# A change to a kernel

A Trainium2 kernel in Tile. Each change is traced through the code before it is run; then its result is given, and at the end why.

## The inputs

From the reference program:

~~~python
D_MODEL = 1024
BATCH = 1
SEQ = 256
DEPTH = 2
N_EVEN = (DEPTH + 1) // 2
N_ODD = DEPTH // 2
HEAD_DIM = 64
ATT_HEADS = D_MODEL // (2 * HEAD_DIM)
ATT_WIDTH = ATT_HEADS * HEAD_DIM
ROPE_DIM = HEAD_DIM // 4
ROPE_THETA = 500000.0
DILATED_BRANCHES = ((128, 1), (512, 4), (2048, 16))
ATT_BLOCK = 128
NEG_INF = -1e30
SSM_WIDTH = D_MODEL - ATT_WIDTH
SSM_GROUP = 16
SSM_GROUPS = SSM_WIDTH // SSM_GROUP
SSM_STATE = 64
EVEN_IN = 3 * ATT_WIDTH + SSM_WIDTH
LRU_WIDTH = D_MODEL
LRU_BLOCKS = 4
LRU_BLOCK_DIM = LRU_WIDTH // LRU_BLOCKS
CONV_WIDTH = 4
RG_C = 8.0
FFN_HIDDEN = -(-8 * D_MODEL // (3 * 256)) * 256
NORM_EPS = 1e-6
GRID_W = 64
ROPE_THETA_2 = 10000.0
Q_BLOCK = 128
EPS = 1e-6
N_MIXERS = 2
N_MEM = 256
MEM_HEADS = 4
MEM_HEAD_DIM = 128
MEM_W = MEM_HEADS * MEM_HEAD_DIM
MLA_HEADS = 8
MLA_Q_RANK = 384
MLA_KV_RANK = 256
MLA_NOPE = 128
MLA_ROPE = 64
MLA_V = 128
MLA_IN_W = MLA_Q_RANK + MLA_KV_RANK + MLA_ROPE
GQA_HEADS = 8
GQA_KV_HEADS = 2
GQA_HEAD_DIM = 128
def setup_inputs(seed=0):
    out = dict(first_inputs(seed))
    for name, value in second_inputs(seed + 1).items():
        if name != "x":
            out[name + "_2"] = value
    return out
def setup_inputs(seed=0):
    import zlib
    import numpy as np
    out = dict(_drawn_inputs(seed))
    spreads = {}
    factors = {'s5_a_re': 8.0,
     'rg_conv_b': 2.902,
     'rg_b_r': 8.0,
     'rg_b_i': 8.0,
     'mem_norm_2': 8.0,
     'norm_mix_2': 6.133,
     'memq_norm_2': 8.0,
     'memk_norm_2': 8.0,
     'mla_q_a_norm_2': 8.0,
     'mla_kv_a_norm_2': 8.0,
     'mla_q_norm_2': 8.0,
     'mla_k_norm_2': 8.0,
     'gqa_q_norm_2': 8.0,
     'gqa_k_norm_2': 8.0}
    for name, (base, spread) in spreads.items():
        noise = np.random.default_rng([zlib.crc32(name.encode()), seed]).standard_normal(out[name].shape)
        drawn = base * np.exp(spread * noise) if base else spread * noise
        out[name] = __import__('jax').numpy.asarray(drawn.astype(out[name].dtype))
    for name, factor in factors.items():
        out[name] = (out[name] * factor).astype(out[name].dtype)
    return out
~~~

## The kernel

This version passes the check below. Parts that the changes do not touch are left out, as marked.

~~~python
import math
from contextlib import ExitStack, contextmanager
import concourse.bass as bass
import concourse.tile as tile
from concourse import mybir
from concourse._compat import with_exitstack
from concourse.masks import make_identity
F32 = mybir.dt.float32
F32R = mybir.dt.float32r
I32 = mybir.dt.int32
AF = mybir.ActivationFunctionType
ALU = mybir.AluOpType
AX = mybir.AxisListType
PSUM = bass.MemoryType.PSUM
P = 128
D = 1024
KD = D // P
FF = 2816
EPS = 1e-6
HALVES = (0, 1)
# ... lines 21 to 35 left out
COLS = {}
# ... lines 37 to 51 left out
class Operand:
    def __init__(self, net, K):
        self.net, self.K = net, K
# ... lines 55 to 59 left out
    def span(self, h, k, n=1):
        q, at = self.quad(k), (k % 4) * P
        return q[:, 0, h, at : at + n * P], q[:, 1, h, at : at + n * P]
# ... lines 63 to 65 left out
class Net:
    def __init__(self, ctx, tc, ins, plan):
# ... lines 68 to 73 stand in the diff
        self.wsp = e(tc.tile_pool(name="wsp", bufs=6))
        self.bigs = e(tc.tile_pool(name="bigs", bufs=10))
        self.slots = e(tc.tile_pool(name="slots", bufs=13))
        self.keep = e(tc.tile_pool(name="keep", bufs=4))
# ... lines 78 to 86 left out
    def slot(self, dt=F32):
        return self.slots.tile([P, 512], dt, name=self.name("s"), tag="slot")
    def big(self, dt=F32):
        return self.bigs.tile([P, 2048], dt, name=self.name("b"), tag="big")
# ... lines 91 to 93 left out
    def bank(self):
        return self.mm.tile([P, 512], F32, name=self.name("pm"), tag="pm")
    def tbank(self):
        return self.tr.tile([P, 512], F32, name=self.name("pt"), tag="pt")
    def junkt(self):
        return self.junk.tile([P, 512], F32, name=self.name("j"), tag="j")
    def col(self, name, i=0, n=1):
        at, _ = COLS[name]
        return self.cpk[:, at + i : at + i + n]
# ... lines 103 to 106 left out
    def add(self, out, a, b):
        return self.tt(out, a, b, ALU.add)
    def sub(self, out, a, b):
        return self.tt(out, a, b, ALU.subtract)
    def ts(self, out, a, s1, op0, s2=None, op1=None):
        if op1 is None:
            return self.nc.vector.tensor_scalar(out=out, in0=a, scalar1=s1, scalar2=None, op0=op0)
        return self.nc.vector.tensor_scalar(out=out, in0=a, scalar1=s1, scalar2=s2, op0=op0, op1=op1)
    def stt(self, out, a, s, b, op0, op1):
        return self.nc.vector.scalar_tensor_tensor(out=out, in0=a, scalar=s, in1=b, op0=op0, op1=op1)
    def act(self, out, a, func=AF.Copy, **kw):
        if func == AF.Copy and not isinstance(kw.get("scale", 1.0), float):
            func = AF.Identity
# ... lines 120 to 127 stand in the diff
        while i < len(specs):
            group, n = [], 0
            while i < len(specs) and n + specs[i][3] - specs[i][2] <= 1024:
                w = specs[i][3] - specs[i][2]
                group.append((n, w, specs[i]))
                n += w
                i += 1
            raw = self.wraw.tile([P, 1024], F32, name=self.name("wr"), tag="wr")
            src = self.ins["wall"][self.wall_at : self.wall_at + P * n]
            self.nc.sync.dma_start(out=raw[:, :n], in_=src.rearrange("(p f) -> p f", p=P))
            self.plan.append((self.wall_at, n, [g[2] for g in group]))
            self.wall_at += P * n
            hi = self.wsp.tile([P, 1024], F32R, name=self.name("wh"), tag="wh")
            lo = self.wsp.tile([P, 1024], F32R, name=self.name("wl"), tag="wl")
            self.act(hi[:, :n], raw[:, :n])
            self.sub(lo[:, :n], raw[:, :n], hi[:, :n].bitcast(F32))
            out += [(hi[:, at : at + w], lo[:, at : at + w]) for at, w, _ in group]
        return out
    def mm3(self, out, xs, ws, first, last):
        (xh, xl), (wh, wl) = xs, ws
# ... lines 148 to 161 stand in the diff
        self.ts(za.bitcast(I32), si, -1, ALU.mult, RSQRT_SEED, ALU.add)
        z, y = za, zb
        for _ in range(3):
            if n == 1:
                self.stt(e, z, w, z, ALU.mult, ALU.mult)
# ... lines 167 to 172 left out
    def sumsq(self, src, width, scale=None):
        parts = []
        for a in src:
            s = self.sm()
            self.act(self.junkt()[:, : a.shape[1]], a, AF.Square, scale=math.sqrt(0.5 / width), accum_out=s)
            parts.append(s)
        w = self.sm()
        if len(parts) == 1:
            self.ts(w, parts[0], 0.5 * EPS, ALU.add)
# ... lines 182 to 194 stand in the diff
            self.act(hi, src[:, : n * P])
            self.sub(lo, src[:, : n * P], hi.bitcast(F32))
        else:
            for i in range(n):
                s = slice(i * P, (i + 1) * P)
                self.act(hi[:, s], src[:, s], scale=gains[i])
                self.stt(lo[:, s], src[:, s], gains[i], hi[:, s].bitcast(F32), ALU.mult, ALU.subtract)
    def gains(self, name):
        return [self.col(name, i) for i in range(COLS[name][1])]
    def residual(self, X, h, ps, post, gains, last=False):
        x = self.x[h]
        halfs = [x[:, 0:512], x[:, 512:1024]]
        if post is not None:
            w = self.sumsq(ps, D)
            mg = []
            for c in (0, 1):
                m = self.slot()
# ... lines 212 to 227 stand in the diff
        for c in (0, 1):
            t = self.slot()
            self.nc.sync.dma_start(out=t, in_=self.ins["gpost"][i, :, c * 512 : (c + 1) * 512])
            tiles.append(t)
        return tiles
    def ffn(self, X, r, gate, up, g_at, u_at, down, post, gains, last=False):
        nc = self.nc
        HT = Operand(self, FF // P)
        for c0 in range(0, FF, 512):
            c1 = min(c0 + 512, FF)
            n = c1 - c0
            if n == 512:
                wg = self.weights([(gate, k * P, g_at + c0, g_at + c1) for k in range(KD)])
                wu = self.weights([(up, k * P, u_at + c0, u_at + c1) for k in range(KD)])
            else:
                both = self.weights(
                    [s for k in range(KD) for s in ((gate, k * P, g_at + c0, g_at + c1), (up, k * P, u_at + c0, u_at + c1))]
# ... lines 245 to 260 stand in the diff
            ks = range(k0, min(k0 + 2, KF - tail))
            ws = self.weights([(down, k * P, c * 512, c * 512 + 512) for k in ks for c in (0, 1)])
            for i, k in enumerate(ks):
                for h in HALVES:
                    for c in (0, 1):
                        self.mm3(acc[h][c], HT.span(h, k), ws[2 * i + c], k == 0, False)
        ks = range(KF - tail, KF)
        ws = self.weights([(down, k * P, c * 512, c * 512 + 512) for k in ks for c in (0, 1)])
        X, R = Operand(self, KD), [None, None]
        for h in HALVES:
            for i, k in enumerate(ks):
                for c in (0, 1):
# ... lines 273 to 279 stand in the diff
        def sink(h, ps):
            acc[h].append(ps)
# ... lines 282 to 288 stand in the diff
        self.ts(tmp, tmp, ROUND, ALU.subtract)
        for c in (TWO_PI_1, TWO_PI_2, TWO_PI_3):
            self.stt(ang, tmp, -c, ang, ALU.mult, ALU.add)
        self.ts(ang, ang, SIN_MAX, ALU.min, -SIN_MAX, ALU.max)
        self.act(sin, ang, AF.Sin)
# ... lines 294 to 315 stand in the diff
            for h in HALVES:
                job[0](s3[:, h], h)
            scale = job[1]
            m, l, rl = self.sm(2), self.sm(2), self.sm(2)
            self.nc.vector.tensor_reduce(out=m, in_=s3, axis=AX.X, op=ALU.max)
            if isinstance(scale, float):
                self.ts(m, m, -scale, ALU.mult)
            else:
                for h in HALVES:
                    self.stt(m[:, h : h + 1], m[:, h : h + 1], -1.0, scale[h], ALU.mult, ALU.mult)
            p3 = self.slot().rearrange("p (h k) -> p h k", h=2)
            for h in HALVES:
                self.act(
                    p3[:, h], s3[:, h], AF.Exp, bias=m[:, h : h + 1],
                    scale=scale if isinstance(scale, float) else scale[h], accum_out=l[:, h : h + 1],
                )
# ... lines 332 to 342 stand in the diff
            hi, lo = (t.rearrange("p (a q) -> p a q", a=2) for t in Y.span(h, k, 2))
            self.act(hi, v[:, :, h], scale=scale)
            if scale == 1.0:
                self.sub(lo, v[:, :, h], hi.bitcast(F32))
            else:
# ... lines 348 to 357 stand in the diff
        v = t.rearrange("p (n d) -> p n d", n=nh)
        self.mul(v, v, f.unsqueeze(2).to_broadcast([P, nh, dh]))
    def memory_kv(self, i):
        X, R = self.memory_operand()
        KT = [self.keep.tile([P, 512], F32, name=self.name("mk"), tag="mk") for _ in range(2)]
        V = [self.keep.tile([P, 512], F32, name=self.name("mk"), tag="mk") for _ in range(2)]
        def k_sink(h, ps):
            ke = self.slot()
# ... lines 366 to 380 stand in the diff
        self.linear(X, f"w_mem_kv{i}", 512, 1024, v_sink)
        return KT, V
    def q_mem_sink(self, i, r, state):
        state["q"], state["s"] = [None, None], [None, None]
        def sink(h, ps):
            qe = self.slot()
            self.act(qe, ps, scale=r[h])
            rs = self.rsqrt(self.head_sumsq(qe, 4, 128), 4)
# ... lines 389 to 409 stand in the diff
        tmp, out = self.slot(), self.slot()
        n = nh * dh
        v = t[:, :n].rearrange("p (n d) -> p n d", n=nh)
        o = out[:, :n].rearrange("p (n d) -> p n d", n=nh)
        self.mul(o, v, C.unsqueeze(1).to_broadcast([P, nh, dh]))
# ... lines 415 to 427 left out
        X = Operand(self, KD)
# ... lines 429 to 434 left out
    def memory_operand(self):
        X, R = self.first_operand("memT", "mem_norm"), []
        for h in HALVES:
            rows = [self.slot() for _ in range(2)]
# ... lines 439 to 442 left out
    def s5_setup(self):
# ... lines 444 to 453 left out
        self.act(rho4, xr, AF.Exp, scale=4.0)
        s1, c1, tmp, tmp2 = cst(), cst(), cst(), cst()
# ... lines 456 to 491 left out
        src = {n: sb[:, i * 512 : (i + 1) * 512] for i, n in enumerate(("b_re", "b_im", "c_re", "c_im"))}
        def wide(outr, outi, x, f):
            p1, p2 = self.slot(), self.slot()
# ... lines 495 to 520 left out
        for r, a in enumerate((a1, a2, a3, a4)):
            p1, p2 = self.slot(), self.slot()
# ... lines 523 to 550 left out
        while m < 64:
            sub = m // 32 + 1
# ... lines 553 to 572 left out
    def s5_states(self, U2):
        H = []
        v = lambda t: t.rearrange("p (b j) -> p b j", b=8)
        for g in (0, 1):
# ... lines 577 to 589 left out
            G = []
# ... lines 591 to 609 left out
    def s5_out(self, U2, H, Y):
        ytm = [self.slot(), self.slot()]
        for g in (0, 1):
            ps = self.bank()
            for b in range(8):
# ... lines 615 to 619 left out
                self.mmul(o, self.CA[1][:, w], H[g][1][:, j], False, True)
            y2 = self.slot()
            self.act(y2, ps, AF.Gelu_apprx_tanh)
            for h in HALVES:
                t = self.slot()
                self.nc.vector.tensor_copy(t[:, 0:256].rearrange("p (b j) -> p b j", b=8), y2.rearrange("p (b j) -> p b j", b=8)[:, :, h * 32 : h * 32 + 32])
                self.nc.vector.transpose(ytm[h][:, g * 256 : (g + 1) * 256], t[:, 0:256])
# ... lines 627 to 635 stand in the diff
                    pt[:, g * 256 : (g + 1) * 256].rearrange("p (k q) -> p k q", k=2),
                )
        for g in (0, 1):
            self.heads_out(YS, 2 * g, yf[g])
        ws = self.weights([("w_glu", k * P, 0, 512) for k in range(4)])
        for g in (0, 1):
            ps = self.bank()
            for m in (0, 1):
# ... lines 644 to 649 stand in the diff
                    self.mmul(o, wh[:, w], yl, False, False)
                    self.mmul(o, wl[:, w], yh, False, k == 3)
            th = self.slot()
            self.act(th, ps, AF.Tanh, scale=0.5)
            self.stt(th, th, 1.0, yf[g], ALU.add, ALU.mult)
            self.heads_out(Y, 4 + 2 * g, th, 0.5)
# ... lines 656 to 668 left out
    def even_mixer(self, X, R):
# ... lines 670 to 679 left out
        bias = self.const.tile([P, 512], F32, name="dil_bias")
# ... lines 681 to 691 left out
        self.linear(X, "ev_w_in", 1536, 2048, u_sink)
        self.s5_setup()
# ... lines 694 to 716 stand in the diff
        self.linear(X, "ev_w_in", 0, 512, q_sink)
# ... lines 718 to 724 stand in the diff
    def dilated_attention(self, qT, kT, vz, bias, Y):
        nc = self.nc
        def soft(ps, nh, nk, b):
            p = self.slot()
            p3 = p.rearrange("p (n k) -> p n k", n=nh)
            m, l, rl = self.sm(nh), self.sm(nh), self.sm(nh)
            self.add(p3, ps.rearrange("p (n k) -> p n k", n=nh), b.unsqueeze(1).to_broadcast([P, nh, nk]))
            nc.vector.tensor_reduce(out=m, in_=p3, axis=AX.X, op=ALU.max)
            self.ts(m, m, -1.0, ALU.mult)
            for n in range(nh):
                self.act(p3[:, n], p3[:, n], AF.Exp, bias=m[:, n : n + 1], accum_out=l[:, n : n + 1])
            nc.vector.reciprocal(rl, l)
# ... lines 737 to 742 stand in the diff
            rows = slice(e * 64, e * 64 + 64)
            for i in range(4):
                self.mmul(
                    ps[:, i * P : (i + 1) * P], qT[0][rows, i * P : (i + 1) * P],
                    kT[i // 2][rows, (i % 2) * 256 : (i % 2) * 256 + P], True, True,
                )
            p0.append(soft(ps, 4, P, bias[:, 0:P]))
        for g in (0, 1):
            po = self.bank()
            for e in (0, 1):
                ps = self.bank()
                rows = slice(e * 64, e * 64 + 64)
                for j in (0, 1):
                    self.mmul(
                        ps[:, j * 256 : (j + 1) * 256], qT[1][rows, (2 * g + j) * P : (2 * g + j + 1) * P],
                        kT[g][rows, j * 256 : (j + 1) * 256], True, True,
# ... lines 759 to 776 stand in the diff
        m4, hbr, hbi, e, s, s2 = (self.const.tile([P, 8], F32, name=n) for n in ("m4", "hbr", "hbi", "lru_e", "lru_s", "lru_s2"))
        self.stt(e, lam, -1.0, lam, ALU.mult, ALU.max)
        self.act(e, e, AF.Exp, scale=-1.0)
        self.ts(s, e, 2.0, ALU.add)
# ... lines 781 to 789 left out
        self.ts(s, s, 4.0, ALU.mult)
        self.stt(m4, e, -8.0, s, ALU.mult, ALU.add)
        self.ts(hbr, self.col("b_r", 0, 8), 0.5, ALU.mult)
        self.ts(hbi, self.col("b_i", 0, 8), 0.5, ALU.mult)
        v8 = lambda t: t.rearrange("p (k t) -> p k t", k=8)
        xb, xc = v8(self.big()), v8(self.big())
        def x_sink(c):
# ... lines 797 to 830 stand in the diff
                for m in (0, 1):
                    o = ps[:, m * 256 : (m + 1) * 256]
                    w = slice(q * 256 + m * P, q * 256 + (m + 1) * P)
                    for k in (0, 1):
                        wh, wl = ws[k]
                        xh, xl = v8(XH)[:, 2 * b + k], v8(XL)[:, 2 * b + k]
                        self.mmul(o, wh[:, w], xh, k == 0, False)
                        self.mmul(o, wh[:, w], xl, False, False)
# ... lines 839 to 844 stand in the diff
            self.ts(la[:, n], ta[:, n], 1.0, ALU.add, m4[:, n : n + 1], ALU.mult)
        for n in range(8):
# ... lines 847 to 851 left out
        for n in range(0, 8, 2):
            s = slice(n, n + 2)
            self.stt(ti[:, s], ti[:, s], 1.0, xc[:, s], ALU.add, ALU.mult)
            self.stt(la[:, s], ta[:, s], 1.0, la[:, s], ALU.add, ALU.mult)
# ... lines 856 to 867 stand in the diff
                        y[:, i * P : (i + 1) * P].rearrange("p (r j) -> p r j", r=4),
                        pt[:, i * P : (i + 1) * P].rearrange("p (r j) -> p r j", r=4),
                        hs[:, 4 * c + i, h * P : (h + 1) * P].rearrange("p (j r) -> p r j", r=4),
                    )
                self.parts(Y, h, 4 * c, y, 4)
        return self.project_out(Y, "od_w_out", 2, "ffn_pre1")
    def rope_tables(self, src, dim, nq):
# ... lines 875 to 887 left out
    def mla_layer(self, X, R):
        tabs = self.rope_tables("rope64", 64, 8)
        CQ, CKV = Operand(self, 3), Operand(self, 2)
        rq, rkv = [None, None], [None, None]
        kpT = self.slot()
        Y = Operand(self, 12)
# ... lines 894 to 900 left out
        kv_latent = latent(CKV, rkv, 2, "kv_a")
        def kv_sink(h, ps):
# ... lines 903 to 905 left out
            rs = self.rsqrt(self.sumsq([z[:, 0:64]], 64), 1)
# ... lines 907 to 915 stand in the diff
        self.linear(X, "mla_w_in", 704, 1216, self.q_mem_sink(0, R, mem))
        qT, kT, V = self.big(), self.big(), self.big()
# ... lines 918 to 963 stand in the diff
        qT, kT, V = self.big(), self.slot(), self.slot()
        head = lambda T, n: T.rearrange("p (n t) -> p n t", n=n)
        qs = [[None, None], [None, None]]
        def kv_sink(h, ps):
            t = self.slot()
            self.act(t[:, 0:256], ps[:, 0:256], scale=R[h])
# ... lines 970 to 979 stand in the diff
                self.act(t, ps, scale=R[h])
                rs, sc = self.rsqrt(self.head_sumsq(t, 4, 128), 4), self.sm(4)
# ... lines 982 to 991 stand in the diff
        for c in (0, 1):
            self.linear(X, "gqa_w_in", c * 512, c * 512 + 512, q_sink(c))
        self.linear(X, "gqa_w_in", 1536, 2048, self.q_mem_sink(1, R, mem))
# ... lines 995 to 1005 stand in the diff
        c = self.const
# ... lines 1007 to 1010 left out
        self.x = [c.tile([P, D], F32, name=f"x{h}") for h in HALVES]
        for h in HALVES:
            nc.sync.dma_start(out=self.x[h], in_=ins["x"][h])
        X = self.first_operand("xT", "mix_pre0")
        R = [self.rsqrt(self.sumsq([self.x[h][:, 0:512], self.x[h][:, 512:1024]], D), 1) for h in HALVES]
        X, R = self.even_mixer(X, R)
        self.dump("x_a", X, R)
        X, R = self.ffn(X, R, "gate0", "up0", 0, 0, "down0", 1, "mix_pre1")
        self.dump("x_b", X, R)
        X, R = self.odd_mixer(X, R)
        self.dump("x_c", X, R)
        X, R = self.ffn(X, R, "gate1", "up1", 0, 0, "down1", 3, "mix2_0")
        self.dump("x_d", X, R)
        X, R = self.mla_layer(X, R)
        self.dump("x_e", X, R)
        X, R = self.ffn(X, R, "gu2_0", "gu2_0", 0, FF, "down2_0", None, "mix2_1")
        self.dump("x_f", X, R)
        X, R = self.gqa_layer(X, R)
# ... lines 1029 to 1056 left out
def _shape_constants(order):
# ... lines 1058 to 1063 left out
    bias = np.zeros((P, 512), np.float32)
# ... lines 1065 to 1084 left out
    for name, shape in _INS.items():
# ... lines 1086 to 1094 left out
def _arrays(a, plan):
    import numpy as np
    order = _token_order()
    bias, inv, axial = _shape_constants(order)
# ... lines 1099 to 1124 left out
    for at, n, group in plan:
        dst = wall[at : at + P * n].reshape(P, n)
        o = 0
        for m, r0, c0, c1 in group:
# ... lines 1129 to 1165 left out
    mem = a["mem_2"][0]
# ... lines 1167 to 1170 left out
    post = np.stack([a["norm_mix_post"][0], a["norm_ffn_post"][0], a["norm_mix_post"][1], a["norm_ffn_post"][1]])
# ... lines 1172 to 1188 left out
    for dim, gq, gk in (
        (64, a["mla_q_norm_2"][0, 128:], a["mla_k_norm_2"][0, 128:]),
        (128, a["gqa_q_norm_2"][0], a["gqa_k_norm_2"][0]),
    ):
        cos, sin = axial[dim]
        rows = [cos[:P], sin[:P], cos[P:], sin[P:]]
# ... lines 1195 to 1198 left out
~~~

## The check

Each version is built for the chip and then run in the instruction-level simulator with its race detector on. The run must end, and the outputs must be finite and agree with the reference within bounds. A version can fail by a data race, a semaphore race, a deadlock, NaN or inf, wrong values, a read of memory that it has not written, or a refusal by the build. The simulator fills memory that was never written with NaN and refuses most reads of bytes that still belong to an earlier tile. Tile gives a tile its slot at its first write; tiles of one tag take their slots in the order in which the code first writes them, while other ready work may be reordered; a deadlock over slots is found when the kernel is built.

## Change 1, to the kernel above

~~~diff
--- before.py
+++ after.py
@@ -68,6 +68,9 @@
         self.tc, self.nc, self.ins, self.plan = tc, tc.nc, ins, plan
         self.n = 0
         self.wall_at = 0
+        self.pe_time = 0.0
+        self.pending = []
+        self.running = False
         e = ctx.enter_context
         self.const = e(tc.tile_pool(name="const", bufs=1))
         self.wraw = e(tc.tile_pool(name="wraw", bufs=5))
@@ -120,8 +123,38 @@
         return self.nc.scalar.activation(out, a, func, **kw)
     def mmul(self, out, lhsT, rhs, start, stop):
         self.nc.tensor.matmul(out, lhsT, rhs, start=start, stop=stop)
+        n = 1
+        for d in rhs.shape[1:]:
+            n *= d
+        self.pe_time += max(n, 256) / 2400.0 if rhs.dtype == F32R else n / 600.0
     def transpose(self, out, a):
         self.nc.tensor.transpose(out, a, self.ident)
+        self.pe_time += 0.107
+    def later(self, delay, fn, writes=()):
+        self.pending.append((self.pe_time + delay, fn, set(writes)))
+    def poll(self, due=None):
+        if self.running:
+            return
+        now = self.pe_time if due is None else due
+        ready = [x for x in self.pending if x[0] <= now]
+        if ready:
+            self.pending = [x for x in self.pending if x[0] > now]
+            self.emit(sorted(ready, key=lambda x: x[0]))
+    def emit(self, items):
+        was, self.running = self.running, True
+        for _, fn, _ in items:
+            fn()
+        self.running = was
+    def need(self, *keys):
+        keys = set(keys)
+        while any(x[2] & keys for x in self.pending):
+            last = max(i for i, x in enumerate(self.pending) if x[2] & keys)
+            items, self.pending = self.pending[: last + 1], self.pending[last + 1 :]
+            self.emit(items)
+    def flush(self):
+        while self.pending:
+            items, self.pending = self.pending, []
+            self.emit(items)
     def weights(self, specs):
         out = []
         i = 0
@@ -148,14 +181,21 @@
         self.mmul(out, xh, wh, first, False)
         self.mmul(out, xh, wl, False, False)
         self.mmul(out, xl, wh, False, last)
-    def linear(self, X, mat, c0, c1, sink, halves=HALVES, row0=0):
-        K = X.K
-        ws = self.weights([(mat, row0 + k * P, c0, c1) for k in range(K)])
-        for h in halves:
-            ps = self.bank()[:, : c1 - c0]
-            for k in range(K):
-                self.mm3(ps, X.span(h, k), ws[k], k == 0, k == K - 1)
-            sink(h, ps)
+        self.poll()
+    def group(self, X, h, ws, n, order=None):
+        order = list(range(X.K)) if order is None else order
+        ps = None
+        for k in order:
+            self.need((X, h, k))
+            if ps is None:
+                ps = self.bank()[:, :n]
+            self.mm3(ps, X.span(h, k), ws[k], k == order[0], k == order[-1])
+        return ps
+    def linear(self, X, mat, c0, c1, sink, order=None):
+        order = list(range(X.K)) if order is None else order
+        ws = dict(zip(order, self.weights([(mat, k * P, c0, c1) for k in order])))
+        for h in HALVES:
+            sink(h, self.group(X, h, ws, c1 - c0, order))
     def rsqrt(self, w, n):
         si, za, zb, e = self.sm(n, I32), self.sm(n), self.sm(n), self.sm(n)
         self.ts(si, w.bitcast(I32), 1, ALU.logical_shift_right)
@@ -182,13 +222,19 @@
         else:
             self.ts(w, parts[0], parts[1], ALU.add, 0.5 * EPS, ALU.add)
         return w
-    def to_features(self, X, h, k0, slices, gains=None):
+    def to_features(self, X, h, k0, slices, gains=None, delay=2.0):
         for g in range(0, len(slices), 4):
-            part = slices[g : g + 4]
-            ps = self.tbank()
-            for i, a in enumerate(part):
-                self.transpose(ps[:, i * P : (i + 1) * P], a)
-            self.parts(X, h, k0 + g, ps, len(part), None if gains is None else gains[g : g + 4])
+            def go(g=g, part=slices[g : g + 4]):
+                ps = self.tbank()
+                for i, a in enumerate(part):
+                    self.transpose(ps[:, i * P : (i + 1) * P], a)
+                self.parts(X, h, k0 + g, ps, len(part), None if gains is None else gains[g : g + 4])
+            self.later(delay + 0.1 * g, go, [(X, h, k0 + k) for k in range(g, min(g + 4, len(slices)))])
+    def transpose4(self, slices):
+        pt = self.tbank()
+        for i, a in enumerate(slices):
+            self.transpose(pt[:, i * P : (i + 1) * P], a)
+        return pt
     def parts(self, X, h, k, src, n, gains=None):
         hi, lo = X.span(h, k, n)
         if gains is None:
@@ -212,16 +258,18 @@
                 self.mul(m, ps[c], post[c])
                 mg.append(m)
             r = self.rsqrt(w, 1)
+            delay = 6.0
             for c in (0, 1):
                 self.stt(halfs[c], mg[c], r, halfs[c], ALU.mult, ALU.add)
         else:
+            delay = 2.0
             for c in (0, 1):
                 self.add(halfs[c], ps[c], halfs[c])
         if last:
             for c in (0, 1):
                 self.nc.sync.dma_start(out=self.ins["out"][h, :, c * 512 : (c + 1) * 512], in_=halfs[c])
             return None
-        self.to_features(X, h, 0, [x[:, k * P : (k + 1) * P] for k in range(KD)], self.gains(gains))
+        self.to_features(X, h, 0, [x[:, k * P : (k + 1) * P] for k in range(KD)], self.gains(gains), delay)
         return self.rsqrt(self.sumsq(halfs, D), 1)
     def load_post(self, i):
         tiles = []
@@ -245,16 +293,14 @@
                 )
                 wg, wu = both[0::2], both[1::2]
             for h in HALVES:
-                G, U = self.bank()[:, :n], self.bank()[:, :n]
-                for ps, ws in ((G, wg), (U, wu)):
-                    for k in range(KD):
-                        self.mm3(ps, X.span(h, k), ws[k], k == 0, k == KD - 1)
+                G, U = self.group(X, h, wg, n), self.group(X, h, wu, n)
                 s, t = self.slot(), self.slot()
                 self.act(s[:, :n], G, AF.Silu, scale=r[h])
                 self.stt(t[:, :n], U, r[h], s[:, :n], ALU.mult, ALU.mult)
                 self.to_features(HT, h, c0 // P, [t[:, i * P : (i + 1) * P] for i in range(n // P)])
         gp = None if post is None else self.load_post(post)
         KF = FF // P
+        self.flush()
         acc = {h: [self.bank(), self.bank()] for h in HALVES}
         tail = 6
         for k0 in range(0, KF - tail, 2):
@@ -273,7 +319,7 @@
                     self.mm3(acc[h][c], HT.span(h, k), ws[2 * i + c], False, k == KF - 1)
             R[h] = self.residual(X, h, acc[h], gp, gains, last)
         return X, R
-    def project_out(self, Y, mat, post, gains):
+    def project_out(self, Y, mat, post, gains, order=None):
         gp = None if post is None else self.load_post(post)
         acc = {h: [] for h in HALVES}
         X, R = Operand(self, KD), [None, None]
@@ -282,7 +328,7 @@
             if len(acc[h]) == 2:
                 R[h] = self.residual(X, h, acc[h], gp, gains)
         for c in (0, 1):
-            self.linear(Y, mat, c * 512, c * 512 + 512, sink)
+            self.linear(Y, mat, c * 512, c * 512 + 512, sink, order)
         return X, R
     def sincos(self, ang, sin, cos, tmp):
         self.ts(tmp, ang, 1.0 / (2.0 * math.pi), ALU.mult, ROUND, ALU.add)
@@ -294,22 +340,21 @@
         self.stt(tmp, ang, -1.0, ang, ALU.mult, ALU.max)
         self.ts(tmp, tmp, -1.0, ALU.mult, 0.5 * math.pi, ALU.add)
         self.act(cos, tmp, AF.Sin)
-    def attention(self, jobs, depth=2):
-        late, po = [], [None]
+    def attention(self, jobs, Y):
+        po = [None]
         def finish(i, p3, job):
             if i % 2 == 0:
                 po[0] = self.bank()
             out = po[0][:, (i % 2) * 256 : (i % 2 + 1) * 256]
-            pt = self.tbank()
-            for kt in (0, 1):
-                for h in HALVES:
-                    self.transpose(pt[:, (kt * 2 + h) * P : (kt * 2 + h + 1) * P], p3[:, h, kt * P : (kt + 1) * P])
+            pt = self.transpose4([p3[:, h, kt * P : (kt + 1) * P] for kt in (0, 1) for h in HALVES])
             pT = self.slot()
             self.act(pT, pt)
-            for kt in (0, 1):
-                self.mmul(out, job[2](kt), pT[:, kt * 256 : (kt + 1) * 256], kt == 0, kt == 1)
-            if i % 2:
-                job[3](po[0])
+            def values():
+                for kt in (0, 1):
+                    self.mmul(out, job[2](kt), pT[:, kt * 256 : (kt + 1) * 256], kt == 0, kt == 1)
+                if i % 2:
+                    self.heads_out(Y, job[3] - 1, po[0])
+            self.later(0.8, values, [(Y, h, job[3] - j) for h in HALVES for j in range(i % 2 + 1)])
         for i, job in enumerate(jobs):
             ps = self.bank()
             s3 = ps.rearrange("p (h k) -> p h k", h=2)
@@ -332,11 +377,8 @@
             self.nc.vector.reciprocal(rl, l)
             for h in HALVES:
                 self.ts(p3[:, h], p3[:, h], rl[:, h : h + 1], ALU.mult)
-            late.append((i, p3, job))
-            if len(late) > depth:
-                finish(*late.pop(0))
-        for x in late:
-            finish(*x)
+            self.later(3.0, lambda i=i, p3=p3, job=job: finish(i, p3, job), [(Y, h, job[3] - j) for h in HALVES for j in range(i % 2 + 1)])
+            self.poll()
     def heads_out(self, Y, k, src, scale=1.0):
         v = src.rearrange("p (a h q) -> p a h q", a=2, h=2)
         for h in HALVES:
@@ -348,10 +390,14 @@
                 self.stt(lo, v[:, :, h], scale, hi.bitcast(F32), ALU.mult, ALU.subtract)
     def head_sumsq(self, src, nh, dh):
         sq, w = self.junkt(), self.sm(nh)
-        self.act(sq[:, : nh * dh], src, AF.Square, scale=math.sqrt(0.5 / dh))
-        self.nc.vector.tensor_reduce(
-            out=w, in_=sq[:, : nh * dh].rearrange("p (n d) -> p n d", n=nh), axis=AX.X, op=ALU.add
-        )
+        if nh <= 4:
+            for i in range(nh):
+                self.act(sq[:, :dh], src[:, i * dh : (i + 1) * dh], AF.Square, scale=math.sqrt(0.5 / dh), accum_out=w[:, i : i + 1])
+        else:
+            self.act(sq[:, : nh * dh], src, AF.Square, scale=math.sqrt(0.5 / dh))
+            self.nc.vector.tensor_reduce(
+                out=w, in_=sq[:, : nh * dh].rearrange("p (n d) -> p n d", n=nh), axis=AX.X, op=ALU.add
+            )
         self.ts(w, w, 0.5 * EPS, ALU.add)
         return w
     def scale_heads(self, t, f, nh, dh):
@@ -366,15 +412,15 @@
             self.act(ke, ps, scale=R[h])
             rs = self.rsqrt(self.head_sumsq(ke, 4, 128), 4)
             self.scale_heads(ke, rs, 4, 128)
-            pt = self.tbank()
-            for n in range(4):
-                self.transpose(pt[:, n * P : (n + 1) * P], ke[:, n * P : (n + 1) * P])
-            for j in (0, 1):
-                self.act(
-                    KT[j].rearrange("p (n t) -> p n t", n=2)[:, :, h * P : (h + 1) * P],
-                    pt[:, j * 256 : (j + 1) * 256].rearrange("p (n t) -> p n t", n=2),
-                    scale=self.col(f"memk{i}"),
-                )
+            def go():
+                pt = self.transpose4([ke[:, n * P : (n + 1) * P] for n in range(4)])
+                for j in (0, 1):
+                    self.act(
+                        KT[j].rearrange("p (n t) -> p n t", n=2)[:, :, h * P : (h + 1) * P],
+                        pt[:, j * 256 : (j + 1) * 256].rearrange("p (n t) -> p n t", n=2),
+                        scale=self.col(f"memk{i}"),
+                    )
+            self.later(5.0, go, [("mem_kv", i)])
         def v_sink(h, ps):
             self.act(V[h], ps, scale=R[h])
         self.linear(X, f"w_mem_kv{i}", 0, 512, k_sink)
@@ -389,21 +435,22 @@
             sc = self.sm(4)
             self.ts(sc, rs, 128.0 ** -0.5, ALU.mult)
             state["s"][h] = sc
-            pt = self.tbank()
-            for n in range(4):
-                self.transpose(pt[:, n * P : (n + 1) * P], qe[:, n * P : (n + 1) * P])
-            qT = self.slot()
-            self.act(qT, pt, scale=self.col(f"memq{i}"))
-            state["q"][h] = qT
+            def go():
+                pt = self.transpose4([qe[:, n * P : (n + 1) * P] for n in range(4)])
+                qT = self.slot()
+                self.act(qT, pt, scale=self.col(f"memq{i}"))
+                state["q"][h] = qT
+            self.later(1.0, go, [("mem_q", i)])
         return sink
-    def memory_jobs(self, state, kv, Y, k0):
+    def memory_jobs(self, i, state, kv, k0):
         KT, V = kv
         def job(n):
             def scores(o, h):
+                self.need(("mem_kv", i), ("mem_q", i))
                 k = KT[n // 2][:, (n % 2) * 256 : (n % 2 + 1) * 256]
                 self.mmul(o, state["q"][h][:, n * P : (n + 1) * P], k, True, True)
             scale = [state["s"][h][:, n : n + 1] for h in HALVES]
-            return scores, scale, lambda kt: V[kt][:, n * P : (n + 1) * P], lambda po: self.heads_out(Y, k0 + n - 1, po)
+            return scores, scale, lambda kt: V[kt][:, n * P : (n + 1) * P], k0 + n
         return [job(n) for n in range(4)]
     def axial(self, t, C, S, nh, dh):
         q = dh // 4
@@ -627,9 +674,7 @@
         YS = Operand(self, 4)
         yf = [self.slot(), self.slot()]
         for h in HALVES:
-            pt = self.tbank()
-            for k in range(4):
-                self.transpose(pt[:, k * P : (k + 1) * P], ytm[h][:, k * P : (k + 1) * P])
+            pt = self.transpose4([ytm[h][:, k * P : (k + 1) * P] for k in range(4)])
             for g in (0, 1):
                 self.act(
                     yf[g].rearrange("p (k q) -> p k q", k=2)[:, :, h * P : (h + 1) * P],
@@ -644,6 +689,7 @@
                 o = ps[:, m * 256 : (m + 1) * 256].rearrange("p (h q) -> p h q", h=2)
                 w = slice((2 * g + m) * P, (2 * g + m + 1) * P)
                 for k in range(4):
+                    self.need(*[(YS, h, k) for h in HALVES])
                     yh, yl = YS.both(k)
                     wh, wl = ws[k]
                     self.mmul(o, wh[:, w], yh, k == 0, False)
@@ -694,23 +740,21 @@
         qk_big = self.big()
         qT, kT = ([qk_big[:, i * 512 : (i + 1) * 512] for i in ij] for ij in ((0, 1), (2, 3)))
         vz = [self.slot(), self.slot()]
-        def qk(h, ps):
+        def qk(h, ps, out):
             t = self.slot()
             self.act(t, ps, scale=R[h])
             self.rope(h, t)
-            pt = self.tbank()
-            for i in range(4):
-                self.transpose(pt[:, i * P : (i + 1) * P], t[:, i * P : (i + 1) * P])
-            return pt
+            self.later(3.0, lambda: out(self.transpose4([t[:, i * P : (i + 1) * P] for i in range(4)])), ["qk"])
         def q_sink(h, ps):
-            self.act(qT[h], qk(h, ps), scale=0.125)
+            qk(h, ps, lambda pt: self.act(qT[h], pt, scale=0.125))
         def k_sink(h, ps):
-            pt = qk(h, ps)
-            for g in (0, 1):
-                self.act(
-                    kT[g].rearrange("p (i t) -> p i t", i=2)[:, :, h * P : (h + 1) * P],
-                    pt[:, g * 256 : (g + 1) * 256].rearrange("p (i t) -> p i t", i=2),
-                )
+            def out(pt):
+                for g in (0, 1):
+                    self.act(
+                        kT[g].rearrange("p (i t) -> p i t", i=2)[:, :, h * P : (h + 1) * P],
+                        pt[:, g * 256 : (g + 1) * 256].rearrange("p (i t) -> p i t", i=2),
+                    )
+            qk(h, ps, out)
         def v_sink(h, ps):
             self.act(vz[h], ps, scale=R[h])
         self.linear(X, "ev_w_in", 512, 1024, k_sink)
@@ -718,7 +762,7 @@
         self.linear(X, "ev_w_in", 1024, 1536, v_sink)
         H = self.s5_states(U2)
         Y = Operand(self, KD)
-        self.mem_kv = self.memory_kv(0)
+        self.need("qk")
         self.dilated_attention(qT, kT, vz, bias, Y)
         self.s5_out(U2, H, Y)
         return self.project_out(Y, "ev_w_out", 0, "ffn_pre0")
@@ -737,6 +781,20 @@
             for n in range(nh):
                 self.ts(p3[:, n], p3[:, n], rl[:, n : n + 1], ALU.mult)
             return p3
+        def finish(g, e, j, p0, p1, po):
+            i = 2 * g + j
+            rows = slice(e * 64, e * 64 + 64)
+            pt = self.transpose4([p0[:, i], p1[:, j, 0:P], p1[:, j, P:256]])
+            pT = self.slot()
+            self.act(pT[:, 0:384], pt[:, 0:384])
+            o = po[rows, j * 256 : (j + 1) * 256]
+            hd = slice((2 * i + e) * 64, (2 * i + e) * 64 + 64)
+            def values():
+                self.mmul(o, vz[0][:, hd], pT[:, 0:256], True, False)
+                self.mmul(o[:, P:256], vz[1][:, hd], pT[:, 256:384], False, True)
+                if e == 1 and j == 1:
+                    self.heads_out(Y, 2 * g, po)
+            self.later(0.8, values, [(Y, h, 2 * g + b) for h in HALVES for b in (0, 1)])
         p0 = []
         for e in (0, 1):
             ps = self.bank()
@@ -759,18 +817,10 @@
                     )
                 p1 = soft(ps, 2, 256, bias[:, 256:512])
                 for j in (0, 1):
-                    i = 2 * g + j
-                    pt = self.tbank()
-                    self.transpose(pt[:, 0:P], p0[e][:, i])
-                    self.transpose(pt[:, P : 2 * P], p1[:, j, 0:P])
-                    self.transpose(pt[:, 2 * P : 3 * P], p1[:, j, P:256])
-                    pT = self.slot()
-                    self.act(pT[:, 0:384], pt[:, 0:384])
-                    o = po[rows, j * 256 : (j + 1) * 256]
-                    hd = slice((2 * i + e) * 64, (2 * i + e) * 64 + 64)
-                    self.mmul(o, vz[0][:, hd], pT[:, 0:256], True, False)
-                    self.mmul(o[:, P:256], vz[1][:, hd], pT[:, 256:384], False, True)
-            self.heads_out(Y, 2 * g, po)
+                    self.later(
+                        4.0, lambda a=(g, e, j, p0[e], p1, po): finish(*a), [(Y, h, 2 * g + b) for h in HALVES for b in (0, 1)]
+                    )
+                self.poll()
     def odd_mixer(self, X, R):
         nc = self.nc
         lam = self.col("lam", 0, 8)
@@ -797,34 +847,37 @@
             def sink(h, ps):
                 t = self.slot()
                 self.act(t, ps, scale=R[h])
-                pt = self.tbank()
-                for i in range(4):
-                    self.transpose(pt[:, i * P : (i + 1) * P], t[:, i * P : (i + 1) * P])
-                for i in range(4):
-                    self.act(
-                        xb[:, 4 * c + i, h * P : (h + 1) * P].rearrange("p (j r) -> p r j", r=4),
-                        pt[:, i * P : (i + 1) * P].rearrange("p (r j) -> p r j", r=4),
-                    )
+                def go():
+                    pt = self.transpose4([t[:, i * P : (i + 1) * P] for i in range(4)])
+                    for i in range(4):
+                        self.act(
+                            xb[:, 4 * c + i, h * P : (h + 1) * P].rearrange("p (j r) -> p r j", r=4),
+                            pt[:, i * P : (i + 1) * P].rearrange("p (r j) -> p r j", r=4),
+                        )
+                self.later(1.0, go, [("xb", c)])
             return sink
+        XH, XL = self.big(F32R), self.big(F32R)
+        def conv(c):
+            self.need(("xb", c))
+            for k in range(4 * c, 4 * c + 4):
+                w = [self.col("conv_w", 8 * i + k) for i in range(4)]
+                self.act(xc[:, k], xb[:, k], AF.Identity, scale=w[3], bias=self.col("conv_b", k))
+                for lag in (1, 2, 3):
+                    self.stt(xc[:, k, lag:], xb[:, k, : 256 - lag], w[3 - lag], xc[:, k, lag:], ALU.mult, ALU.add)
+                self.act(v8(XH)[:, k], xc[:, k])
+                self.sub(v8(XL)[:, k], xc[:, k], v8(XH)[:, k].bitcast(F32))
         for c in (0, 1):
             self.linear(X, "od_w_in", c * 512, c * 512 + 512, x_sink(c))
-        XH, XL = self.big(F32R), self.big(F32R)
-        for k in range(8):
-            w = [self.col("conv_w", 8 * i + k) for i in range(4)]
-            self.act(xc[:, k], xb[:, k], AF.Identity, scale=w[3], bias=self.col("conv_b", k))
-            for lag in (1, 2, 3):
-                self.stt(xc[:, k, lag:], xb[:, k, : 256 - lag], w[3 - lag], xc[:, k, lag:], ALU.mult, ALU.add)
-            self.act(v8(XH)[:, k], xc[:, k])
-            self.sub(v8(XL)[:, k], xc[:, k], v8(XH)[:, k].bitcast(F32))
+            self.later(2.0, lambda c=c: conv(c), [("xc", c)])
         gz = [[self.slot(), self.slot()] for _ in HALVES]
         def gate_sink(c):
             def sink(h, ps):
                 self.act(gz[h][c], ps, AF.Gelu_apprx_tanh, scale=R[h])
             return sink
-        for c in (0, 1):
-            self.linear(X, "od_w_in", 1024 + c * 512, 1536 + c * 512, gate_sink(c))
+        self.linear(X, "od_w_in", 1024, 1536, gate_sink(0))
         ta, ti = v8(self.big()), v8(self.big())
         for b in range(4):
+            self.need(("xc", b // 2))
             ws = self.weights([("rg", b * 256 + k * P, 0, 512) for k in (0, 1)])
             for q, (dst, bias) in enumerate(((ta, hbr), (ti, hbi))):
                 ps = self.bank()
@@ -839,6 +892,7 @@
                         self.mmul(o, wl[:, w], xh, False, k == 1)
                     n = 2 * b + m
                     self.act(dst[:, n], o, AF.Tanh, scale=0.5, bias=bias[:, n : n + 1])
+        self.linear(X, "od_w_in", 1536, 2048, gate_sink(1))
         hs = v8(self.big())
         la = v8(self.big())
         for n in range(8):
@@ -856,12 +910,11 @@
             self.mul(ti[:, s], ti[:, s], la[:, s])
             for k in (n, n + 1):
                 nc.vector.tensor_tensor_scan(out=hs[:, k], data0=ta[:, k], data1=ti[:, k], initial=0.0, op0=ALU.mult, op1=ALU.add)
+        self.mem_kv = self.memory_kv(0)
         Y = Operand(self, KD)
         for h in HALVES:
             for c in (0, 1):
-                pt = self.tbank()
-                for i in range(4):
-                    self.transpose(pt[:, i * P : (i + 1) * P], gz[h][c][:, i * P : (i + 1) * P])
+                pt = self.transpose4([gz[h][c][:, i * P : (i + 1) * P] for i in range(4)])
                 y = self.slot()
                 for i in range(4):
                     self.mul(
@@ -907,9 +960,7 @@
             self.ts(z[:, 0:64], z[:, 0:64], rs, ALU.mult)
             t = self.axial(z, *tabs["k", h], 1, 64)
             self.nc.vector.tensor_copy(t[:, 64:128], t[:, 0:64])
-            pt = self.tbank()
-            self.transpose(pt[:, 0:P], t[:, 0:P])
-            self.act(kpT[:, h * P : (h + 1) * P], pt[:, 0:P])
+            self.later(6.0, lambda: self.act(kpT[:, h * P : (h + 1) * P], self.transpose4([t[:, 0:P]])[:, 0:P]), ["kpe"])
         self.linear(X, "mla_w_in", 0, 384, latent(CQ, rq, 3, "q_a"))
         self.linear(X, "mla_w_in", 384, 704, kv_sink)
         mem = {}
@@ -918,46 +969,45 @@
         qpT = [self.slot(), self.slot()]
         V3 = V.rearrange("p (t d) -> p t d", t=2)
         head = lambda T: T.rearrange("p (n t) -> p n t", n=8)
-        def nope_sink(T, rz, gain, n0):
+        def nope_sink(T, rz, gain, n0, key):
             def sink(h, ps):
                 t = self.slot()
                 self.act(t, ps, scale=rz[h])
                 self.scale_heads(t, self.rsqrt(self.head_sumsq(t, 4, 128), 4), 4, 128)
-                pt = self.tbank()
-                for i in range(4):
-                    self.transpose(pt[:, i * P : (i + 1) * P], t[:, i * P : (i + 1) * P])
-                self.act(
-                    head(T)[:, n0 : n0 + 4, h * P : (h + 1) * P], pt.rearrange("p (n t) -> p n t", n=4), scale=self.col(gain)
-                )
+                def go():
+                    pt = self.transpose4([t[:, i * P : (i + 1) * P] for i in range(4)])
+                    self.act(
+                        head(T)[:, n0 : n0 + 4, h * P : (h + 1) * P], pt.rearrange("p (n t) -> p n t", n=4), scale=self.col(gain)
+                    )
+                self.later(5.0, go, [(key, n0)])
             return sink
         def rope_sink(h, ps):
             t = self.slot()
             self.act(t, ps, scale=rq[h])
             self.scale_heads(t, self.rsqrt(self.head_sumsq(t, 8, 64), 8), 8, 64)
             t = self.axial(t, *tabs["q", h], 8, 64)
-            pt = self.tbank()
-            for i in range(4):
-                self.transpose(pt[:, i * P : (i + 1) * P], t[:, i * P : (i + 1) * P])
-            self.act(qpT[h], pt)
+            self.later(7.0, lambda: self.act(qpT[h], self.transpose4([t[:, i * P : (i + 1) * P] for i in range(4)])), ["qpe"])
         def v_sink(c):
             def sink(h, ps):
                 self.act(V3[:, h, c * 512 : (c + 1) * 512], ps, scale=rkv[h])
             return sink
+        self.linear(CKV, "w_kv_b", 0, 512, nope_sink(kT, rkv, "k_nope", 0, "k"))
         self.linear(CQ, "w_q_b", 1024, 1536, rope_sink)
-        for c in (0, 1):
-            self.linear(CQ, "w_q_b", c * 512, c * 512 + 512, nope_sink(qT, rq, "q_nope", 4 * c))
-            self.linear(CKV, "w_kv_b", c * 512, c * 512 + 512, nope_sink(kT, rkv, "k_nope", 4 * c))
+        self.linear(CQ, "w_q_b", 0, 512, nope_sink(qT, rq, "q_nope", 0, "q"))
+        self.linear(CKV, "w_kv_b", 512, 1024, nope_sink(kT, rkv, "k_nope", 4, "k"))
+        self.linear(CQ, "w_q_b", 512, 1024, nope_sink(qT, rq, "q_nope", 4, "q"))
         for c in (0, 1):
             self.linear(CKV, "w_kv_b", 1024 + c * 512, 1536 + c * 512, v_sink(c))
         def job(n):
             def scores(o, h):
+                self.need("kpe", "qpe", ("k", n // 4 * 4), ("q", n // 4 * 4))
                 e = slice((n % 2) * 64, (n % 2) * 64 + 64)
                 self.mmul(o, head(qT)[:, n, h * P : (h + 1) * P], head(kT)[:, n], True, False)
                 self.mmul(o, qpT[h][e, (n // 2) * P : (n // 2 + 1) * P], kpT[e, 0:256], False, True)
-            return scores, 192.0 ** -0.5, lambda kt: V3[:, kt, n * P : (n + 1) * P], lambda po: self.heads_out(Y, n - 1, po)
-        self.attention(self.memory_jobs(mem, self.mem_kv, Y, 8) + [job(n) for n in range(8)])
+            return scores, 192.0 ** -0.5, lambda kt: V3[:, kt, n * P : (n + 1) * P], n
+        self.attention(self.memory_jobs(0, mem, self.mem_kv, 8) + [job(n) for n in range(8)], Y)
         self.mem_kv = self.memory_kv(1)
-        return self.project_out(Y, "w_out2_0", None, "ffn2_0")
+        return self.project_out(Y, "w_out2_0", None, "ffn2_0", [8, 9, 10, 11, 0, 1, 2, 3, 4, 5, 6, 7])
     def gqa_layer(self, X, R):
         tabs = self.rope_tables("rope128", 128, 8)
         Y = Operand(self, 12)
@@ -970,10 +1020,10 @@
             self.act(V[:, h * 256 : (h + 1) * 256], ps[:, 256:512], scale=R[h])
             self.scale_heads(t[:, 0:256], self.rsqrt(self.head_sumsq(t[:, 0:256], 2, 128), 2), 2, 128)
             t = self.axial(t, *tabs["k", h], 2, 128)
-            pt = self.tbank()
-            for i in (0, 1):
-                self.transpose(pt[:, i * P : (i + 1) * P], t[:, i * P : (i + 1) * P])
-            self.act(head(kT, 2)[:, :, h * P : (h + 1) * P], pt[:, 0:256].rearrange("p (n t) -> p n t", n=2))
+            def go():
+                pt = self.transpose4([t[:, i * P : (i + 1) * P] for i in (0, 1)])
+                self.act(head(kT, 2)[:, :, h * P : (h + 1) * P], pt[:, 0:256].rearrange("p (n t) -> p n t", n=2))
+            self.later(6.0, go, ["gk"])
         def q_sink(c):
             def sink(h, ps):
                 t = self.slot()
@@ -982,10 +1032,10 @@
                 self.ts(sc, rs, 128.0 ** -0.5, ALU.mult)
                 qs[c][h] = sc
                 t = self.axial(t, *tabs["q", h], 4, 128)
-                pt = self.tbank()
-                for i in range(4):
-                    self.transpose(pt[:, i * P : (i + 1) * P], t[:, i * P : (i + 1) * P])
-                self.act(head(qT, 8)[:, 4 * c : 4 * c + 4, h * P : (h + 1) * P], pt.rearrange("p (n t) -> p n t", n=4))
+                def go():
+                    pt = self.transpose4([t[:, i * P : (i + 1) * P] for i in range(4)])
+                    self.act(head(qT, 8)[:, 4 * c : 4 * c + 4, h * P : (h + 1) * P], pt.rearrange("p (n t) -> p n t", n=4))
+                self.later(4.0, go, [("gq", c)])
             return sink
         mem = {}
         self.linear(X, "gqa_w_in", 1024, 1536, kv_sink)
@@ -995,11 +1045,12 @@
         def job(n):
             g = n // 4
             def scores(o, h):
+                self.need("gk", ("gq", g))
                 self.mmul(o, head(qT, 8)[:, n, h * P : (h + 1) * P], head(kT, 2)[:, g], True, True)
             scale = [qs[g][h][:, n % 4 : n % 4 + 1] for h in HALVES]
             v = lambda kt: V[:, kt * 256 + g * P : kt * 256 + (g + 1) * P]
-            return scores, scale, v, lambda po: self.heads_out(Y, n - 1, po)
-        self.attention([job(n) for n in range(8)] + self.memory_jobs(mem, self.mem_kv, Y, 8))
+            return scores, scale, v, n
+        self.attention([job(n) for n in range(8)] + self.memory_jobs(1, mem, self.mem_kv, 8), Y)
         return self.project_out(Y, "w_out2_1", None, "ffn2_1")
     def run(self):
         nc, ins = self.nc, self.ins
~~~

### Trace

1. Inventory, in diff order.
- `Net.__init__`: host-side `pe_time`, `pending`, `running`.
- `mmul`/`transpose` advance `pe_time`; `later`, `poll`, `emit`, `need`, `flush` are new.
- `mm3` polls; `group` is new; `linear` uses it, with `order`.
- `to_features` is deferred and keyed `(X, h, k)`; `transpose4` takes one `tbank`.
- `residual` passes a delay; `ffn` uses `group` and a `flush` before `acc`.
- `project_out` gains `order`.
- `attention`: `finish` (tbank, slot, `po[0]`) and `values` are deferred separately.
- `head_sumsq` uses `accum_out` into `w[:, i:i+1]`.
- `memory_kv`, `q_mem_sink` and `memory_jobs` are deferred, with needs.
- `s5_out`: `transpose4` and `need(YS)`.
- `even_mixer`: deferred qk and `need("qk")`; `memory_kv(0)` moves to `odd_mixer`.
- `dilated_attention`: deferred `finish`/`values`.
- `odd_mixer`: deferred xb and conv, gate order changed.
- `mla_layer`, `gqa_layer`: deferred transposes, keys, new orders.

2. `emit` and `poll`. `ready` is sorted by due time and `pending` keeps the rest. While `running` is true, `poll` returns, so a function that calls `later` inside an emission only appends. Its child cannot run in that same batch. Two parents due together therefore both run before either child. This matters wherever a child reads mutable shared state.

3. `group` and `need`. `need((X, h, k))` emits a prefix of `pending` up to the last match and repeats until no match remains. Children such as `values` carry the same Y keys, so parent then child are both drained before `X.span(h, k)` is read. `ps` is taken after the first need. For `project_out` with order 8..11 then 0..7, `dict(zip(order, ...))` pairs each weight with its k, and start/stop use `order[0]` and `order[-1]`. This closes.

4. Closures in `to_features`: `g` and `part` are defaults, and keys run `g` to `min(g+4, len)`. For `len(slices)` = 3 (CQ), keys are 0, 1, 2. In `ffn`, HT at `c0//P` is keyed from `range(g, ...)`, not `k0`: a key (HT, h, 0..3) stands for every chunk. Does a reader miss data? The down loop calls `mm3` on HT directly, but `self.flush()` stands before it, and it loops until `pending` is empty. Closed by that flush.

5. `head_sumsq`, nh = 4, dh = 128: `sq[:, :128]` is overwritten four times as scratch, and each pass accumulates into its own column of `w`. The following `ts` on `w` reads all four written columns. ScalarE offers an accumulator output, as the Trainium skill's ScalarE page says. Legal.

6. `dilated_attention`. Its lambda binds `a=(g, e, j, p0[e], p1, po)`, so each `finish` carries its own `po`. Children `values` run in their parents' order, and the last of a pair (e=1, j=1) calls `heads_out(Y, 2*g, po)` on that same argument. This `po` cannot be switched by the other g. The `need("qk")` before it covers kT and qT writes. Closed.

7. `attention`. Here `po` is a one-element list shared by all jobs. `finish(i)` for even i does `po[0] = self.bank()`, and `out` is captured at finish time. But `values` for odd i does `self.heads_out(Y, job[3] - 1, po[0])`, reading `po[0]` when it runs. Question: can `finish(i+1)` replace `po[0]` before `values(i)` runs?

8. Costs in `mla_layer`. A plain F32 matmul with 256 columns adds 256/600 = 0.427; a transpose adds 0.107. Memory-job scores are two matmuls, 0.853. An MLA job has four, 1.707. `finish` has four transposes, 0.428. Before attention, the v linears add 4 groups x 2 k x 3 x 0.2133 = 5.12, above the last nope delay 5.0, so that q item has been emitted by the last `mm3` poll; earlier items are older. `pending` is empty at job 0, T = 0.

9. Run by hand:
- job 0: T = 0.853, f0 due 3.853, nothing ready.
- job 1: T = 1.707, f1 due 4.707.
- job 2: T = 2.56, f2 due 5.56.
- job 3: T = 3.413, f3 due 6.413. The appended f3 does not affect f0, since 3.413 < 3.853.
- job 4 (MLA): T = 5.12, f4 due 8.12. Ready: f0, f1. f0 sets `po[0]` = bank A, T = 5.548, v0 due 6.348. f1 keeps A, T = 5.976, v1 due 6.776.
- job 5: T = 7.683. Ready, sorted: f2 (5.56), v0 (6.348), f3 (6.413), v1 (6.776).

10. In that batch f2 executes `po[0] = self.bank()`, bank B. v0 writes A[:, 0:256]. f3 defines its `out` in B. v1 writes A[:, 256:512], then calls `heads_out(Y, 8, po[0])`, and `po[0]` is B. The writers of B are v2 and v3, appended during this batch and not yet traced. So `self.act(hi, v[:, :, h], scale=scale)` reads tile B before any instruction has written it, while A's result is never read. Does a `need` in job 5's scores prevent this? Its keys `kpe`, `qpe`, `k`, `q` match nothing pending, so no prefix is drained. The suspicion stands.

11. Does it depend on the schedule? No: `pe_time` is Python arithmetic at trace time, so the order is fixed for every chip or simulator schedule. Tile orders the accesses it sees, so the read precedes the later write; there is no data race between these two.

12. The same in `gqa_layer`: jobs cost 0.853. At job 4, T = 4.267, f0 runs and v0 is due 5.495. At job 5, T = 5.547, f1 runs, T = 5.975, v1 due 6.775; v0 then brings T to 6.828. At job 6, T = 7.682: f2 (5.56), f3 (6.413), v1 (6.775). Again f2 replaces the bank before v1.

13. Remaining places. `odd_mixer`: `need(("xc", b // 2))` emits conv, which itself needs `("xb", c)`; nested `emit` restores `running`. Conv binds `c=c`. The mla/gqa sinks have per-call `t` and `h`. The moved `memory_kv(0)` is written before `mla_layer`, with `("mem_kv", i)` needed in scores. Slot pressure from deferred `t` tiles cannot be totalled, because the lines are partly left out.

14. Weighing. A slot deadlock is only possible and unproved. The `po[0]` read is certain: v1 reads a PSUM tile that no instruction has written yet. Its slot is given only at a first write, so the read meets unwritten bytes or another tile's bytes. The forecast is a read of unwritten memory, ahead of NaN or wrong values that it would otherwise lead to.

Verdict before the run: it reads memory that it has not written, or goes out of bounds (chance of passing: 4 in 100).

### Result

The version read memory that it had not written, or went out of bounds.

~~~text
RuntimeError: Attempt to read data for psum tensor pm1567_7168 (id: 232) accessed memory that's potentially conflicting with
  - pm1542_7091 (line 98, id: 225)
~~~

## Trying a fix

Step 10 found it: pm1567_7168 (id 232) is likely bank B, read through `po[0]` before its first write, and pm1542_7091 (id 225) the tile that still holds those bytes. Each `values` must keep the bank that its own `finish` wrote into.

~~~diff
--- before.py
+++ after.py
@@ -346,5 +346,6 @@
             if i % 2 == 0:
                 po[0] = self.bank()
-            out = po[0][:, (i % 2) * 256 : (i % 2 + 1) * 256]
+            bank = po[0]
+            out = bank[:, (i % 2) * 256 : (i % 2 + 1) * 256]
             pt = self.transpose4([p3[:, h, kt * P : (kt + 1) * P] for kt in (0, 1) for h in HALVES])
             pT = self.slot()
@@ -354,5 +355,5 @@
                     self.mmul(out, job[2](kt), pT[:, kt * 256 : (kt + 1) * 256], kt == 0, kt == 1)
                 if i % 2:
-                    self.heads_out(Y, job[3] - 1, po[0])
+                    self.heads_out(Y, job[3] - 1, bank)
             self.later(0.8, values, [(Y, h, job[3] - j) for h in HALVES for j in range(i % 2 + 1)])
         for i, job in enumerate(jobs):
~~~

`bank` is local to each call of `finish`, so v1 reads A after v0 and v1 filled it, whatever f2 puts in `po[0]`. The even and odd `finish` of a pair stay in order. No tile is added, and B is now first touched by its writer. The build already accepted the slot lifetimes of the version before this patch, and the patch changes only which bank `heads_out` reads in `attention`, which makes a deadlock unlikely. Remaining risk: a value fault or race later than the point where the simulator stopped. Chance of passing: 88 in 100.

The patched version passed the check.

The pass confirms that `heads_out` must use the bank that its own `finish` took. That `finish` "wrote into" the bank, as said before the run, is not exact: `finish` only takes the bank and its slice, and the matmuls in `values` write it. It cures the fault: the local name adds no tile and no ordering, and every deferral of the change stays. The changed lines were run together, and the patched version was not run on a chip. No printed place shows the same slip; `dilated_attention` already passes `po` as an argument. That the other deferrals bring no slot deadlock is confirmed for this build.

## Why change 1 failed

The deciding rule, that a tile gets its slot at its first write and that most reads of bytes that still belong to an earlier tile are refused, comes from the check's text; the late lookup comes from the code. The kernel before the change called `job[3](po[0])` straight after the matmuls inside `finish`, so nothing could rebind the cell between. By the code a chip would be harmed too: `Y` takes another bank's contents.

The trace in hindsight. The forecast was right, by the real cause. Steps 9 and 10 decided it; their times recount correctly. Step 4 misreads the keys of `to_features`: the code writes `(X, h, k0 + k) for k in range(g, min(g + 4, len(slices)))`, so each chunk of HT has its own keys, from `c0 // P` on, and no key stands for every chunk; its conclusion holds, since `self.flush()` drains them all before the down loop. Step 12 is false in its numbers. "At job 4, T = 4.267" omits the second half's `mem_q` item, still pending when `gqa_layer` enters `attention`: due 1.0, emitted at job 1, adding 0.428. So job 4 stands at 4.695. "v0 is due 5.495" should be 5.923, and "T = 7.682" should be 8.111, with `finish(2)` due 5.988, not 5.56, `finish(3)` 6.841 and `values(1)` 7.204. The order, and so the conclusion, stays. Step 13 left slot pressure open on left-out lines; the patched version keeps those deferrals and passed, so they do not deadlock. The message settles step 14's alternative: the bytes were another tile's.

To carry over. When a change defers code into closures, find each mutable cell that they read when they run (here `po[0]`), and check whether anything that runs between the queueing and that read, another queued item or direct code, can rebind it. Where it can, and the closure wants the value of the moment when it is made, bind the value then; otherwise follow the order in which the queue runs its items, here by due time in `poll` and by place in the list in `need` and `flush`.
